# A change to a kernel

A Trainium2 kernel in Tile for eight cores. Each change is traced through the code before it is run; then its result is given, and at the end why.

## The inputs

From the reference program:

~~~python
D_MODEL = 1024
BATCH = 1
SEQ = 1024
DEPTH = 1
GRID_W = 64
CTX_LEN = 256
SSD_HEADS = 16
SSD_HEAD_DIM = 64
SSD_INNER = SSD_HEADS * SSD_HEAD_DIM
SSD_GROUPS = 2
SSD_STATE = 128
SSD_CONV = 5
SSD_CHUNK = 128
SSD_XBC = SSD_INNER + 2 * SSD_GROUPS * SSD_STATE
SSD_COLS = SSD_XBC + 2 * SSD_HEADS
FFT_GROUPS = 4
FFT_GROUP_DIM = 128
FFT_WIDTH = FFT_GROUPS * FFT_GROUP_DIM
GMLP_GROUPS = 4
GMLP_GROUP_DIM = 128
GMLP_WIDTH = GMLP_GROUPS * GMLP_GROUP_DIM
GMLP_CHUNK = 128
N_BRANCH = 3
D_FF = 2816
FFN_CONV = 3
EPS = 1e-6
OFF_DT = SSD_XBC
OFF_Z = SSD_COLS
OFF_FFT = OFF_Z + SSD_INNER
OFF_GMLP = OFF_FFT + FFT_WIDTH
OFF_GATE = OFF_GMLP + 2 * GMLP_WIDTH
IN_COLS = OFF_GATE + N_BRANCH * D_MODEL
IN_SPLIT = (OFF_DT, OFF_Z, OFF_FFT, OFF_GMLP, OFF_GATE)
kernel_name = "hybrid_ssd_fnet_gmlp_convffn_dit"
_first_inputs = setup_float32
_narrow_inputs = setup_float32
~~~

The reference program's inputs, by name, type and shape, before any split over the cores:

~~~text
x: bfloat16 [1, 1024, 1024]
c: bfloat16 [1, 1024]
ctx: bfloat16 [1, 256, 1024]
c_ctx: bfloat16 [1024]
w_mod: bfloat16 [1, 1024, 6144]
b_mod: bfloat16 [1, 6144]
norm1_w: bfloat16 [1, 1024]
w_in: bfloat16 [1, 1024, 7200]
ssd_conv_w: bfloat16 [1, 5, 1536]
ssd_conv_b: bfloat16 [1, 1536]
ssd_a_log: bfloat16 [1, 2, 16]
ssd_dt_bias: bfloat16 [1, 2, 16]
ssd_d: bfloat16 [1, 16]
ssd_norm_w: bfloat16 [1, 1024]
gmlp_w_s: bfloat16 [1, 4, 128, 128]
gmlp_b_s: bfloat16 [1, 4, 128]
w_ssd_o: bfloat16 [1, 1024, 1024]
w_fft_o: bfloat16 [1, 512, 1024]
w_gmlp_o: bfloat16 [1, 512, 1024]
w_out: bfloat16 [1, 1024, 1024]
norm2_w: bfloat16 [1, 1024]
ffn_w_up: bfloat16 [1, 1024, 5632]
ffn_conv_w: bfloat16 [1, 3, 5632]
ffn_conv_b: bfloat16 [1, 5632]
ffn_w_down: bfloat16 [1, 2816, 1024]
final_norm_w: bfloat16 [1024]
~~~

## The kernel

This version passes the check below. Parts that the changes do not touch are left out, as marked.

~~~python
import math
import numpy as np
import ml_dtypes
from concourse import mybir
import concourse.bass as bass
AF = mybir.ActivationFunctionType
OP = mybir.AluOpType
BF = mybir.dt.bfloat16
F32 = mybir.dt.float32
EPS = 1e-6
RG = [list(range(8))]
def input_shard_spec():
# ... lines 13 to 16 left out
def _consts():
    i = np.arange(128)
    k, q = i[:, None], i[None, :]
    ident = (k == q)
    cst = np.concatenate([ident, k <= q, k >= q, np.ones((128, 128)), k > q, k < q], axis=1)
    ang = 2 * np.pi * np.outer(i, i) / 128.0
    s = 1.0 / math.sqrt(128.0)
    dft = np.stack([np.concatenate([np.cos(ang[:, 64 * h:64 * h + 64]), np.sin(ang[:, 64 * h:64 * h + 64])], axis=1)
# ... lines 25 to 29 left out
        a = 2 * np.pi * ((l[:, :, None] * (2 * kk + par)[None, None, :]) % 1024) / 1024.0
        seq[:, :, par, 0, :] = np.cos(a).transpose(1, 0, 2) / 32.0
        seq[:, :, par, 1, :] = -np.sin(a).transpose(1, 0, 2) / 32.0
    b = ml_dtypes.bfloat16
    return cst.astype(np.float32).astype(b), dft.astype(b), seq.reshape(128, 8192).astype(b)
def kernel(tc, ins, outs):
    nc = tc.nc
    V, A, G, T, SY = nc.vector, nc.scalar, nc.gpsimd, nc.tensor, nc.sync
    DEP = mybir.DependencyInfo(mybir.DependencyClass.Sync, mybir.DependencyReason.DATA)
    def gate(load, after):
        if after is not None:
            tc.add_manual_dep(load.ins, after.ins.name, DEP, reason="pace")
        return load
    cst_np, dft_np, seq_np = _consts()
    cst_d = nc.inline_tensor(cst_np, name="cst_tab")
    dft_d = nc.inline_tensor(dft_np, name="dft_tab")
    seq_d = nc.inline_tensor(seq_np, name="seq_tab")
    pid = SY.partition_id()
    pida = A.partition_id()
    def mm(out, lhsT, rhs, start, stop):
        return T.matmul(out, lhsT, rhs, start=start, stop=stop)
    with tc.sbuf_pool(name="P", bufs=1) as P, tc.psum_pool(name="PS", bufs=8) as PP:
        def ps(shape, dt=F32):
            return PP.tile(shape, dt, tag="ps", name="ps")
        w_in = ins["w_in"][0].rearrange("(k p) c -> p k c", p=128)
        cst = P.tile([128, 6, 128], BF, name="cst")
# ... lines 56 to 65 stand in the diff
        fnwb = P.tile([128, 1024], BF, name="fnwb")
        ident = cst[:, 0, :]
        mh = P.tile([128, 2], F32, name="mh")
        V.memset(mh[:], -0.5)
        def rsq(ap):
            G.tensor_tensor(ap, ap, mh[:ap.shape[0], 0:ap.shape[1]], OP.pow)
        WA = P.tile([128, 8, 1024], BF, tag="WA", name="wssd")
# ... lines 73 to 127 stand in the diff
        sm1 = S.tile([128, 16, 2], F32, name="sm1")
        pm = ps([128, 4])
        for t in range(2):
            for k in range(8):
                mm(pm[:, 2 * t:2 * t + 2], wmod1[:, k, t * 128:(t + 1) * 128], sc[:, k, :], k == 0, k == 7)
        V.tensor_copy(sm1i[:], pm[:])
        with tc.collective(replica_groups=RG, shared_outs=[sm1[:]], sems=1) as cc:
# ... lines 135 to 141 stand in the diff
            A.activation(sq[:n, :], src[:n, :], AF.Square, accum_out=ss[:n, :])
            V.tensor_scalar(ss[:n, :], ss[:n, :], 1.0 / 1024, EPS, OP.mult, OP.add)
# ... lines 144 to 180 stand in the diff
            T.transpose(pf[:, k, :], w_f[:, k, :], ident)
        A.copy(w_fT[:], pf[:])
        for h in range(2):
            pw = ps([128, 4, 128])
            for k in range(4):
                mm(pw[:, k, :], w_fT[:, 4 * h + k, :], dftc[:], True, True)
            A.copy(w_tok[:, 4 * h:4 * h + 4, 256:384], pw[:])
        gate(SY.dma_start(out=w_tok[:, :, 384:768], in_=w_in[:, :, bass.ds(4128 + pid * 384, 384)]), last_mod)
        gate(SY.dma_start(out=wmod2[:], in_=wm[:, :, bass.ds(2048 + pid * 512, 512)]), last_mod)
        seqA = [P.tile([128, 2, 2, 2, 512], BF, tag="K20a%d" % h, name="seq%d" % h) for h in range(2)]
        for h in range(2):
            SY.dma_start(out=seqA[h][:], in_=seq_d[:, 4096 * h:4096 * h + 4096].rearrange(
                "p (c a b k) -> p c a b k", c=2, a=2, b=2))
        wsr = S.tile([128, 128], BF, name="wsr")
        gate(SY.dma_start(out=wsr[:], in_=ins["gmlp_w_s"][0][bass.ds(g4, 1), :, :].rearrange("a q s -> (a q) s")), last_mod)
# ... lines 196 to 204 stand in the diff
        pdt = ps([128, 10, 4])
# ... lines 206 to 228 stand in the diff
        eal = S.tile([128, 4], F32, name="eal")
        A.activation(eal[:], hcf[:, 4:8], AF.Exp)
        dtv = S.tile([128, 10, 4], F32, name="dtv")
        V.tensor_tensor(dtv[:], pdt[:], hcf[:, 0:4].unsqueeze(1).to_broadcast([128, 10, 4]), OP.add)
        dte = S.tile([128, 10, 4], F32, name="dte")
        A.activation(dte[:], dtv[:], AF.Abs)
        A.activation(dte[:], dte[:], AF.Exp, scale=-1.0)
        A.activation(dte[:], dte[:], AF.Ln, bias=1.0)
        dt = S.tile([128, 10, 4], F32, name="dt")
        V.scalar_tensor_tensor(dt[:], dtv[:], 0.0, dte[:], OP.max, OP.add)
        la = S.tile([128, 10, 4], F32, name="la")
        V.scalar_tensor_tensor(la[:], dt[:], -1.0, eal[:].unsqueeze(1).to_broadcast([128, 10, 4]), OP.mult, OP.mult)
        lhl = S.tile([128, 2, 40], BF, name="lhl")
        laf = la[:].rearrange("p c j -> p (c j)")
        V.tensor_copy(lhl[:, 0, :], laf)
        V.tensor_tensor(lhl[:, 1, :], laf, lhl[:, 0, :], OP.subtract)
        pcum = ps([128, 5, 40])
        for kd in range(5):
            for b in range(2):
                mm(pcum[:, kd, :], cst[:, kd + 1, :], lhl[:, b, :], b == 0, b == 1)
        E = S.tile([128, 5, 10, 4], F32, name="E")
        A.activation(E[:].rearrange("p a c j -> p a (c j)"), pcum[:], AF.Exp)
        Ein = S.tile([128, 8, 4], F32, name="Ein")
        V.tensor_copy(Ein[:, :, 0:2], E[:, 0, 0:8, 0:2])
        V.tensor_copy(Ein[:, :, 2:4], E[:, 1, 0:8, 2:4])
        idD = S.tile([128, 2, 128], BF, name="idD")
        for h in range(2):
            V.tensor_scalar(idD[:, h, :], ident, hcf[:, 8 + h:9 + h], None, OP.mult)
        sm2i = S.tile([128, 8], F32, name="sm2i")
        sm2 = S.tile([128, 32, 2], F32, name="sm2")
        pm2 = ps([128, 8])
        for t in range(4):
            for k in range(8):
                mm(pm2[:, 2 * t:2 * t + 2], wmod2[:, k, t * 128:(t + 1) * 128], sc[:, k, :], k == 0, k == 7)
        V.tensor_copy(sm2i[:], pm2[:])
        with tc.collective(replica_groups=RG, shared_outs=[sm2[:]], sems=1) as cc:
            inc = cc.remote_dma_broadcast_einops(sm2[:].rearrange("p (r t) v -> p r (t v)", r=8), sm2i[:],
# ... lines 266 to 272 stand in the diff
            for h in range(2):
                gb = S.tile([128, 4, 128], BF, tag="gb", name="gb", bufs=2)
                G.tensor_copy(gb[:], mod2[:, t0 + 4 * h:t0 + 4 * h + 4].unsqueeze(2).to_broadcast([128, 4, 128]))
# ... lines 276 to 282 stand in the diff
            V.tensor_copy(fcp[:, 2 * i:2 * i + 2, :], pfr[:].rearrange("p (a b) -> p a b", a=2))
        sz = S.tile([128, 8, 128], BF, tag="xn128", name="sz")
        uv = S.tile([128, 8, 128], BF, tag="xn32", name="uv")
        Pt = S.tile([128, 8, 128], BF, tag="sq", name="Pt")
        tokmm = []
        for c in range(8):
            pa = ps([128, 384])
            for k in range(8):
                i = mm(pa[:], hlT[:, k, c * 128:(c + 1) * 128], w_tok[:, k, 0:384], k == 0, k == 7)
            tokmm.append(i)
            tz = S.tile([128, 2, 128], F32, tag="tz", name="tz", bufs=2)
# ... lines 294 to 302 stand in the diff
        x_tok = S.tile([128, 10, 128], BF, tag="raw", bufs=2, name="x_tok")
        B_tok = S.tile([128, 10, 128], BF, tag="raw", bufs=2, name="B_tok")
        for src, dst in ((xT, x_tok), (BT, B_tok)):
            for (c0, n) in ((0, 8), (8, 2)):
                pt = ps([128, 8, 128], BF)
# ... lines 308 to 321 stand in the diff
            for q in range(2):
                c = 2 * c2 + q
                mm(pst[:, q, :], B_tok[:, c, :], xw[:, c, :, :].rearrange("p a e -> p (a e)"), True, True)
            A.copy(st[:, 2 * c2:2 * c2 + 2, :, :].rearrange("p c a e -> p c (a e)"), pst[:])
        prev = P.tile([128, 8, 4, 64], BF, tag="K4", name="prev")
        for d, eng, order in ((0, V, [8, 9] + list(range(8))), (1, G, [9, 8] + list(range(7, -1, -1)))):
            cur = None
            for n, c in enumerate(order):
                if c < 8:
                    A.copy(prev[:, c, 2 * d:2 * d + 2, :], cur[:])
                if n == 9:
                    break
                nxt = S.tile([128, 2, 64], F32, tag="S%d" % d, name="Sst", bufs=2)
                if n == 0:
                    eng.tensor_copy(nxt[:], st[:, c, 2 * d:2 * d + 2, :])
                elif d == 0:
                    for h in range(2):
                        eng.scalar_tensor_tensor(nxt[:, h, :], cur[:, h, :], E[:, 2, c, 2 * d + h:2 * d + h + 1],
                                                 st[:, c, 2 * d + h, :], OP.mult, OP.add)
                else:
# ... lines 342 to 353 stand in the diff
            L = S.tile([128, 2, 2, 128], BF, tag="L", name="L", bufs=3)
            A.activation(L[:].rearrange("p d h q -> p d (h q)"), pd[:], AF.Exp)
            pcb = ps([128, 128])
            o = off(c)
            mm(pcb[:], BT[:, o:o + 128], CT[:, o:o + 128], True, True)
            cbm = S.tile([128, 2, 128], BF, tag="cbm", name="cbm", bufs=2)
            V.tensor_tensor(cbm[:], pcb[:].unsqueeze(1).to_broadcast([128, 2, 128]), cst[:, 1:3, :], OP.mult)
            for h in range(2):
                V.tensor_tensor(L[:, :, h, :], L[:, :, h, :], cbm[:], OP.mult)
            py = ps([128, 384])
            for h in range(2):
                yh = py[:, 64 * h:64 * h + 64]
                mm(yh, idD[:, h, :], x_tok[:, c, 64 * h:64 * h + 64], True, False)
                for d in range(2):
                    mm(yh, L[:, d, h, :], xdt[:, c, 2 * d + h, :], False, d == 1)
            mm(py[:, 128:384], CT[:, o:o + 128], prev[:, c, :, :].rearrange("p a e -> p (a e)"), True, True)
            yo = S.tile([128, 4, 64], F32, tag="yo", name="yo", bufs=2)
            V.tensor_tensor(yo[:], py[:, 128:384].rearrange("p (a e) -> p a e", a=4),
                            Ein[:, c, :].unsqueeze(2).to_broadcast([128, 4, 64]), OP.mult)
# ... lines 373 to 379 stand in the diff
        T.transpose(pws[:], wsr[:], ident)
        A.mul(wsT[:], pws[:], 0.25)
        bs = S.tile([128, 1], F32, name="bs")
        V.tensor_scalar(bs[:], prm[:, BS:BS + 1], 0.5, None, OP.mult)
        psg = ps([128, 8, 64])
        mm(psg[:], wsT[:], uv[:, :, 64:128], True, True)
        V.scalar_tensor_tensor(fgsend[1][:], psg[:], bs[:], uv[:, :, 0:64], OP.add, OP.mult)
        Pf = S.tile([128, 2, 4, 128], BF, tag="w_fT", name="Pf")
        V.tensor_tensor(Pf[:, 0, :, :], Pt[:, 0:4, :], Pt[:, 4:8, :], OP.add)
        V.tensor_tensor(Pf[:, 1, :, :], Pt[:, 0:4, :], Pt[:, 4:8, :], OP.subtract)
        yfT = S.tile([64, 512, 2], BF, name="yfT")
        for par in range(2):
            pfy = ps([64, 512])
            n = 0
            for c in range(4):
                for b in range(2):
                    mm(pfy[:], Pf[:, par, c, 64 * b:64 * b + 64], seqA[c // 2][:, c % 2, par, b, :], n == 0, n == 7)
                    n += 1
            A.copy(yfT[:, :, par], pfy[:])
        ptf = ps([128, 8, 64], BF)
        yfv = yfT[:].rearrange("p a b -> p (a b)")
        for c in range(8):
            T.transpose(ptf[:, c, :], yfv[:, c * 128:(c + 1) * 128], ident[:64, :64])
        V.tensor_copy(fgsend[0][:], ptf[:])
        with tc.collective(replica_groups=RG, shared_outs=[f[:] for f in fgrecv], sems=2) as cc:
            for h in (1, 0):
                inc = cc.remote_dma_broadcast_einops(fgrecv[h][:], fgsend[h][:].rearrange("p s f -> p (s f)"),
# ... lines 407 to 413 stand in the diff
            for k in range(8):
                i = mm(pg[:], hlT[:, k, c * 128:(c + 1) * 128], w_tok[:, k, 384:768], k == 0, k == 7)
            gmm.append(i)
            A.activation(gsend[:, c, :], pg[:], AF.Tanh, scale=0.5)
        with tc.collective(replica_groups=RG, shared_outs=[grecv[:]], sems=1) as cc:
# ... lines 419 to 428 stand in the diff
            gate(SY.dma_start(out=WB[:, 4 * h:4 * h + 4, :], in_=wv(("w_fft_o", "w_gmlp_o")[h])), tokmm[1 + h])
# ... lines 430 to 436 stand in the diff
            wup[i] = view
            for s in range(2):
                gate(SY.dma_start(out=view[:, :, s, :], in_=wu[:, :, s, i, :]), after)
        for n, (tag, cnt) in enumerate((("K20a0", 1), ("K20a1", 1), ("K20b", 2), ("K12b", 1), ("K10", 1))):
            t = P.tile([128, cnt, 8, 2, 256], BF, tag=tag, name="wupk%d" % n)
            for q in range(cnt):
                i = [0, 1, 2, 4, 5][n] + q
                load_up(i, t[:, q], None)
# ... lines 445 to 460 stand in the diff
                    p12 = ps([128, 512])
                    for t in range(4):
                        mm(p12[:], fT[:, 4 * b + t, :], WB[:, 4 * b + t, h * 512:(h + 1) * 512], t == 0, t == 3)
                    V.scalar_tensor_tensor((ab, tb)[b][:, h, :], gfl[:, (1 + b) * 1024 + h * 512:(1 + b) * 1024 + h * 512 + 512],
                                           1.0, p12[:], OP.add, OP.mult)
# ... lines 466 to 485 stand in the diff
                p0 = ps([128, 512])
                for t in range(8):
                    mm(p0[:], yT[:, t, :], WA[:, t, h * 512:(h + 1) * 512], t == 0, t == 7)
                V.scalar_tensor_tensor(tb[:, h, :], gfl[:, h * 512:(h + 1) * 512], 1.0, p0[:], OP.add, OP.mult)
                V.tensor_tensor(m[:, h * 512:(h + 1) * 512], tb[:, h, :], ab[:, h, :], OP.add)
# ... lines 491 to 497 stand in the diff
            for h in range(2):
                hs = slice(h * 512, (h + 1) * 512)
# ... lines 500 to 507 stand in the diff
            V.tensor_scalar(r2[:], r2[:], 1.0 / 1024, EPS, OP.mult, OP.add)
            rsq(r2[:])
# ... lines 510 to 522 stand in the diff
                t = P.tile([128, 8, 1024], BF, tag=tag, name="wdn%d" % n)
                for q in range(0, cnt, 2):
                    SY.dma_start(out=t[:, q:q + 2, :], in_=wd[:, i0 + q:i0 + q + 2, :])
# ... lines 526 to 532 stand in the diff
                        for k in range(8):
                            mm(pu[:, s, q, :], wup[i2][:, k, s, q * 128:(q + 1) * 128], h2T[:, k, :], k == 0, k == 7)
                ca = M.tile([128, 2, 2, 128], F32, tag="ca", name="ca", bufs=3)
                for s in range(2):
                    for q in range(2):
                        ti = s * 22 + 2 * i2 + q
                        A.activation(ca[:, s, q, :], pu[:, s, q, :], AF.Identity, bias=fcp[:, 3, ti:ti + 1],
                                     scale=fcp[:, 1, ti:ti + 1])
                        cr = ca[:, s, q, :].rearrange("p (r t) -> p r t", r=2)
                        pr = pu[:, s, q, :].rearrange("p (r t) -> p r t", r=2)
                        V.scalar_tensor_tensor(cr[:, :, 1:64], pr[:, :, 0:63], fcp[:, 0, ti:ti + 1], cr[:, :, 1:64],
                                               OP.mult, OP.add)
                        V.scalar_tensor_tensor(cr[:, :, 0:63], pr[:, :, 1:64], fcp[:, 2, ti:ti + 1], cr[:, :, 0:63],
                                               OP.mult, OP.add)
# ... lines 547 to 556 stand in the diff
                V.tensor_tensor(tb[:, h, :], pdn[h][:], g12b[:, 1, hs], OP.mult)
                V.tensor_tensor(xr[:, hs], xr[:, hs], tb[:, h, :], OP.add)
                A.activation(x2sq[:, hs], xr[:, hs], AF.Square, accum_out=s3[:, h:h + 1])
# ... lines 560 to 566 stand in the diff
                V.scalar_tensor_tensor(fo[:, hs], xr[:, hs], r2[:], fnwb[:, hs], OP.mult, OP.mult)
            with tc.collective(replica_groups=RG, shared_outs=[f[:] for f in fin], sems=2) as cc:
                for h in range(2):
                    inc = cc.remote_dma_broadcast_einops(fin[h][:], fo[:, h * 512:(h + 1) * 512],
                                                         remote_sem=cc.sems[h], repeat="R p f -> S p R f")
                for h in range(2):
                    cc.wait_inc(cc.sems[h], inc, acquire=[fin[h][:]])
            ov = outs[0][0].rearrange("(r p) f -> p r f", r=8)
            for h in range(2):
                SY.dma_start(out=ov[:, :, h * 512:(h + 1) * 512], in_=fin[h][:])
~~~

## The check

Each version is built for the chip and then run in the instruction-level simulator with its race detector on. The run must end, and the outputs must be finite and agree with the reference within bounds. A version can fail by a data race, a semaphore race, a deadlock, NaN or inf, wrong values, a read of memory that it has not written, or a refusal by the build. The simulator fills memory that was never written with NaN and refuses most reads of bytes that still belong to an earlier tile. Tile gives a tile its slot at its first write; tiles of one tag take their slots in the order in which the code first writes them, while other ready work may be reordered; a deadlock over slots is found when the kernel is built.

## Change 1, to the kernel above

~~~diff
--- before.py
+++ after.py
@@ -56,10 +56,12 @@
         x_own = P.tile([128, 1024], BF, name="x_own")
         grecv = P.tile([128, 8, 384], BF, name="grecv")
         fgrecv = [P.tile([128, 8, 64], BF, name="fgrecv%d" % h) for h in range(2)]
-        yrecv = P.tile([128, 8, 128], BF, name="yrecv")
-        prm = P.tile([128, 96], F32, name="prm")
+        yrecv = P.tile([128, 8, 130], BF, name="yrecv")
+        prmA = P.tile([128, 56], F32, name="prmA")
+        prm = P.tile([128, 40], F32, name="prm")
         fcp = P.tile([128, 4, 44], F32, name="fcp")
-        gsn = P.tile([128, 4], F32, name="gsn")
+        own = P.tile([128, 8, 160], BF, tag="own", name="own")
+        ab = P.tile([128, 2, 512], F32, name="ab")
         A2 = P.tile([128, 8], F32, name="A2")
         SH2 = P.tile([128, 8], F32, name="SH2")
         g12b = P.tile([128, 2, 1024], BF, name="g12b")
@@ -73,55 +75,51 @@
         WB = P.tile([128, 8, 1024], BF, tag="WB", name="wfg")
         WC = P.tile([128, 8, 1024], BF, tag="WC", name="wout")
         hlT = P.tile([128, 8, 1280], BF, tag="K20b", name="hlT")
-        ev = [P.tile([128, 8, 4, 160], BF, tag="K20a%d" % h, name="ev%d" % h) for h in range(2)]
+        ev = [P.tile([128, 2, 8, 2, 160], BF, tag="K20a%d" % h, name="ev%d" % h) for h in range(2)]
         wmod1 = P.tile([128, 8, 256], BF, tag="K4", name="wmod1")
         wmod2 = P.tile([128, 8, 512], BF, tag="K10", name="wmod2")
         w_tok = P.tile([128, 8, 768], BF, tag="K12b", name="w_tok")
         S_ctx = tc.sbuf_pool(name="S", bufs=1)
         S = S_ctx.__enter__()
+        pre = S.tile([128, 1], F32, name="pre")
+        A.activation(pre[:], mh[:, 0:1], AF.Silu)
+        grp = pid // 4
+        g4 = pid // 2
+        offs = [pid * 128, 1024 + grp * 128, 1280 + grp * 128]
         cv = S.tile([128, 2, 8], BF, name="cv")
         A.dma_start(out=cv[:, 0, :], in_=ins["c"][0].rearrange("(p k) -> p k", p=128))
         A.dma_start(out=cv[:, 1, :], in_=ins["c_ctx"].rearrange("(p k) -> p k", p=128))
+        cstr = cst_d[:, :].rearrange("p (a b) -> p a b", a=6)
+        A.dma_start(out=cst[:, 0, :], in_=cstr[:, 0, :])
+        prowA = S.tile([56, 128], BF, name="prowA")
+        A.dma_start(out=prowA[0:8, :], in_=ins["norm1_w"][0].rearrange("(a b) -> a b", b=128))
+        A.dma_start(out=prowA[8:56, :], in_=ins["b_mod"][0].rearrange("(a b) -> a b", b=128))
         wm = ins["w_mod"][0].rearrange("(p k) c -> p k c", p=128)
         SY.dma_start(out=x_own[:], in_=ins["x"][0])
-        c_own = S.tile([32, 1024], BF, tag="c_own", name="c_own")
+        c_own = P.tile([32, 1024], BF, tag="c_own", name="c_own")
         SY.dma_start(out=c_own[:], in_=ins["ctx"][0])
-        SY.dma_start(out=cst[:], in_=cst_d[:, :].rearrange("p (a b) -> p a b", a=6))
         SY.dma_start(out=wmod1[:], in_=wm[:, :, bass.ds(pid * 256, 256)])
-        prow = S.tile([96, 128], BF, name="prow")
-        V.memset(prow[:], 0.0)
-        A.dma_start(out=prow[0:8, :], in_=ins["norm1_w"][0].rearrange("(a b) -> a b", b=128))
-        A.dma_start(out=prow[8:16, :], in_=ins["norm2_w"][0].rearrange("(a b) -> a b", b=128))
-        A.dma_start(out=prow[16:64, :], in_=ins["b_mod"][0].rearrange("(a b) -> a b", b=128))
-        A.dma_start(out=prow[64:72, :], in_=ins["ssd_norm_w"][0].rearrange("(a b) -> a b", b=128))
-        grp = pid // 4
-        g4 = pid // 2
+        w_xbc = P.tile([128, 8, 3, 128], BF, tag="wx", name="w_xbc")
+        SY.dma_start(out=w_xbc[:, :, 2, :], in_=w_in[:, :, bass.ds(offs[2], 128)])
+        w_dt = S.tile([128, 8, 2, 2], BF, name="w_dt")
+        for d in range(2):
+            SY.dma_start(out=w_dt[:, :, d, :], in_=w_in[:, :, bass.ds(1536 + 16 * d + pid * 2, 2)])
+        prow = S.tile([40, 128], BF, name="prow")
+        SY.dma_start(out=cst[:, 1:6, :], in_=cstr[:, 1:6, :])
+        SY.dma_start(out=prow[0:8, :], in_=ins["norm2_w"][0].rearrange("(a b) -> a b", b=128))
+        SY.dma_start(out=prow[8:16, :], in_=ins["ssd_norm_w"][0].rearrange("(a b) -> a b", b=128))
         cw = ins["ssd_conv_w"][0]
         cbv = ins["ssd_conv_b"]
-        offs = [pid * 128, 1024 + grp * 128, 1280 + grp * 128]
-        for j in range(3):
-            SY.dma_start(out=prow[72 + 5 * j:77 + 5 * j, :], in_=cw[:, bass.ds(offs[j], 128)])
-            SY.dma_start(out=prow[87 + j:88 + j, :], in_=cbv[:, bass.ds(offs[j], 128)])
-        SY.dma_start(out=prow[90:91, :], in_=ins["gmlp_b_s"][0][bass.ds(g4, 1), :])
+        for j in (2, 0, 1):
+            SY.dma_start(out=prow[16 + 5 * j:21 + 5 * j, :], in_=cw[:, bass.ds(offs[j], 128)])
+            SY.dma_start(out=prow[31 + j:32 + j, :], in_=cbv[:, bass.ds(offs[j], 128)])
+        SY.dma_start(out=prow[34:35, :], in_=ins["gmlp_b_s"][0][bass.ds(g4, 1), :])
         hc = S.tile([128, 10], BF, name="hc")
         SY.dma_start(out=hc[:, 0:4].rearrange("p (a b) -> p a b", a=2),
                      in_=ins["ssd_dt_bias"][0][:, bass.ds(pid * 2, 2)].partition_broadcast(128))
         SY.dma_start(out=hc[:, 4:8].rearrange("p (a b) -> p a b", a=2),
                      in_=ins["ssd_a_log"][0][:, bass.ds(pid * 2, 2)].partition_broadcast(128))
         SY.dma_start(out=hc[:, 8:10], in_=ins["ssd_d"][0][bass.ds(pid * 2, 2)].partition_broadcast(128))
-        w_xbc = S.tile([128, 8, 3, 128], BF, tag="wx", name="w_xbc")
-        for j in range(3):
-            SY.dma_start(out=w_xbc[:, :, j, :], in_=w_in[:, :, bass.ds(offs[j], 128)])
-        w_dt = S.tile([128, 8, 2, 2], BF, name="w_dt")
-        for d in range(2):
-            SY.dma_start(out=w_dt[:, :, d, :], in_=w_in[:, :, bass.ds(1536 + 16 * d + pid * 2, 2)])
-        w_f = S.tile([128, 8, 128], BF, tag="acc", name="w_f")
-        SY.dma_start(out=w_f[:], in_=w_in[:, :, bass.ds(2592 + g4 * 128, 128)])
-        dftc = S.tile([128, 128], BF, name="dftc")
-        SY.dma_start(out=dftc[:], in_=dft_d[bass.ds(pid, 1), :, :].rearrange("a p c -> (a p) c"))
-        SY.dma_start(out=w_tok[:, :, 0:128], in_=w_in[:, :, bass.ds(1568 + pid * 128, 128)])
-        SY.dma_start(out=w_tok[:, :, 128:192], in_=w_in[:, :, bass.ds(3104 + pid * 64, 64)])
-        SY.dma_start(out=w_tok[:, :, 192:256], in_=w_in[:, :, bass.ds(3616 + pid * 64, 64)])
         sc = S.tile([128, 8, 2], BF, name="silc")
         A.activation(sc[:].rearrange("p k v -> p v k"), cv[:], AF.Silu)
         sm1i = S.tile([128, 4], F32, name="sm1i")
@@ -135,7 +133,6 @@
             inc = cc.remote_dma_broadcast_einops(sm1[:].rearrange("p (r t) v -> p r (t v)", r=8), sm1i[:],
                                                  remote_sem=cc.sems[0], repeat="R p f -> S p R f")
             cc.wait_inc(cc.sems[0], inc, acquire=[sm1[:]])
-        own = S.tile([128, 8, 160], BF, name="own")
         for src, n, o in ((x_own, 128, 0), (c_own, 32, 128)):
             sq = S.tile([128, 1024], BF, tag="sq", name="sq")
             ss = S.tile([128, 1], F32, tag="ss%d" % n, name="ss")
@@ -144,37 +141,64 @@
             rsq(ss[:n, :])
             xn = S.tile([128, 1024], BF, tag="xn%d" % n, name="xn")
             V.tensor_scalar(xn[:n, :], src[:n, :], ss[:n, :], None, OP.mult)
-            pt = ps([128, 8, 128], BF)
-            for k in range(8):
-                T.transpose(pt[:, k, 0:n], xn[:n, k * 128:(k + 1) * 128], ident[:n, :n])
-            if n == 128:
-                V.tensor_copy(own[:, :, o:o + n], pt[:, :, 0:n])
-            else:
-                A.copy(own[:, :, o:o + n], pt[:, :, 0:n])
-        with tc.collective(replica_groups=RG, shared_outs=[e[:] for e in ev], sems=2) as cc:
-            for h in range(2):
+            for h in range(2):
+                pt = ps([128, 4, 128], BF)
+                for k in range(4):
+                    T.transpose(pt[:, k, 0:n], xn[:n, (4 * h + k) * 128:(4 * h + k + 1) * 128], ident[:n, :n])
+                if n == 128 and h == 0:
+                    V.tensor_copy(own[:, 4 * h:4 * h + 4, o:o + n], pt[:, :, 0:n])
+                else:
+                    A.copy(own[:, 4 * h:4 * h + 4, o:o + n], pt[:, :, 0:n])
+        with tc.collective(replica_groups=RG, shared_outs=[e[:] for e in ev], sems=4) as cc:
+            for h in range(4):
                 inc = cc.remote_dma_broadcast_einops(
-                    ev[h][:].rearrange("p r k t -> p r (k t)"),
-                    own[:, 4 * h:4 * h + 4, :].rearrange("p k t -> p (k t)"),
+                    ev[h // 2][:, h % 2].rearrange("p r k t -> p r (k t)"),
+                    own[:, 2 * h:2 * h + 2, :].rearrange("p k t -> p (k t)"),
                     remote_sem=cc.sems[h], repeat="R p f -> S p R f")
-            for h in range(2):
-                cc.wait_inc(cc.sems[h], inc, acquire=[ev[h][:]])
-        ptp = ps([128, 96], BF)
-        T.transpose(ptp[:], prow[:], ident[:96, :96])
-        V.tensor_copy(prm[:], ptp[:])
-        NW1, NW2, BM, SNW, CW, CB, BS = 0, 8, 16, 64, 72, 87, 90
+            for h in range(4):
+                cc.wait_inc(cc.sems[h], inc, acquire=[ev[h // 2][:, h % 2]])
+        ownf = own[:].rearrange("p k t -> p (k t)")
+        warm = ps([128, 512])
+        for i in range(22):
+            mm(warm[:], own[:, 0, 0:128], ownf[:, 0:512], True, True)
+        ptp = ps([128, 56], BF)
+        T.transpose(ptp[:], prowA[:], ident[:56, :56])
+        V.tensor_copy(prmA[:], ptp[:])
+        NW1, BM = 0, 8
         mod1 = S.tile([128, 16, 2], F32, name="mod1")
-        V.tensor_tensor(mod1[:], sm1[:], prm[:, BM:BM + 16].unsqueeze(2).to_broadcast([128, 16, 2]), OP.add)
+        V.tensor_tensor(mod1[:], sm1[:], prmA[:, BM:BM + 16].unsqueeze(2).to_broadcast([128, 16, 2]), OP.add)
         A1 = S.tile([128, 8, 2], F32, name="A1")
         V.scalar_tensor_tensor(A1[:], mod1[:, 8:16, :], 1.0,
-                               prm[:, NW1:NW1 + 8].unsqueeze(2).to_broadcast([128, 8, 2]), OP.add, OP.mult)
-        last_mod = None
+                               prmA[:, NW1:NW1 + 8].unsqueeze(2).to_broadcast([128, 8, 2]), OP.add, OP.mult)
+        first_mod = None
         for k in range(8):
-            e = ev[k // 4]
-            last_mod = V.tensor_scalar(hlT[:, k, 0:1024].rearrange("p (r t) -> p r t", r=8), e[:, :, k % 4, 0:128],
-                                       A1[:, k, 0:1], mod1[:, k, 0:1], OP.mult, OP.add)
-            V.tensor_scalar(hlT[:, k, 1024:1280].rearrange("p (r t) -> p r t", r=8), e[:, :, k % 4, 128:160],
+            e = ev[k // 4][:, (k // 2) % 2]
+            lat_o = hlT[:, k, 0:1024].rearrange("p (r t) -> p r t", r=8)
+            if k % 4 == 3:
+                A.activation(lat_o, e[:, :, k % 2, 0:128], AF.Identity, bias=mod1[:, k, 0:1], scale=A1[:, k, 0:1])
+            else:
+                i = V.tensor_scalar(lat_o, e[:, :, k % 2, 0:128], A1[:, k, 0:1], mod1[:, k, 0:1], OP.mult, OP.add)
+                first_mod = first_mod or i
+            G.tensor_scalar(hlT[:, k, 1024:1280].rearrange("p (r t) -> p r t", r=8), e[:, :, k % 2, 128:160],
                             A1[:, k, 1:2], mod1[:, k, 1:2], OP.mult, OP.add)
+        ptp2 = ps([128, 40], BF)
+        T.transpose(ptp2[:, 0:35], prow[0:35, :], ident[:35, :35])
+        V.tensor_copy(prm[:, 0:35], ptp2[:, 0:35])
+        NW2, SNW, CW, CB, BS = 0, 8, 16, 31, 34
+        dg = S.tile([128, 2, 5, 128], BF, name="dg")
+        for j in range(2):
+            for t in range(5):
+                (V if t < 3 else G).tensor_scalar(dg[:, j, t, :], ident, prm[:, CW + 5 * j + t:CW + 5 * j + t + 1], None, OP.mult)
+        last_mod = first_mod
+        for j in (0, 1):
+            gate(SY.dma_start(out=w_xbc[:, :, j, :], in_=w_in[:, :, bass.ds(offs[j], 128)]), first_mod)
+        w_f = S.tile([128, 8, 128], BF, tag="acc", name="w_f")
+        gate(SY.dma_start(out=w_f[:], in_=w_in[:, :, bass.ds(2592 + g4 * 128, 128)]), first_mod)
+        dftc = S.tile([128, 128], BF, name="dftc")
+        gate(SY.dma_start(out=dftc[:], in_=dft_d[bass.ds(pid, 1), :, :].rearrange("a p c -> (a p) c")), first_mod)
+        gate(SY.dma_start(out=w_tok[:, :, 0:128], in_=w_in[:, :, bass.ds(1568 + pid * 128, 128)]), first_mod)
+        gate(SY.dma_start(out=w_tok[:, :, 128:192], in_=w_in[:, :, bass.ds(3104 + pid * 64, 64)]), first_mod)
+        gate(SY.dma_start(out=w_tok[:, :, 192:256], in_=w_in[:, :, bass.ds(3616 + pid * 64, 64)]), first_mod)
         w_fT = S.tile([128, 8, 128], BF, tag="w_fT", name="w_fT")
         pf = ps([128, 8, 128], BF)
         for k in range(8):
@@ -196,9 +220,9 @@
         frow = [S.tile([88, 128], BF, name="frow%d" % i) for i in range(2)]
         fw = ins["ffn_conv_w"][0].rearrange("j (a b) -> j a b", b=128)
         for j in range(3):
-            gate(A.dma_start(out=frow[j // 2][44 * (j % 2):44 * (j % 2) + 44, :], in_=fw[j]), last_mod)
-        gate(A.dma_start(out=frow[1][44:88, :], in_=ins["ffn_conv_b"][0].rearrange("(a b) -> a b", b=128)), last_mod)
-        gate(A.dma_start(out=fnwb[:], in_=ins["final_norm_w"][:].partition_broadcast(128)), last_mod)
+            gate(SY.dma_start(out=frow[j // 2][44 * (j % 2):44 * (j % 2) + 44, :], in_=fw[j]), last_mod)
+        gate(SY.dma_start(out=frow[1][44:88, :], in_=ins["ffn_conv_b"][0].rearrange("(a b) -> a b", b=128)), last_mod)
+        gate(SY.dma_start(out=fnwb[:], in_=ins["final_norm_w"][:].partition_broadcast(128)), last_mod)
         cT = [S.tile([128, 1284], BF, name="cT%d" % j) for j in range(3)]
         def off(c):
             return c * 128 if c < 8 else 1028 + (c - 8) * 128
@@ -206,23 +230,33 @@
         for c in range(10):
             for k in range(8):
                 mm(pdt[:, c, :], hlT[:, k, c * 128:(c + 1) * 128], w_dt[:, k, :, :].rearrange("p a b -> p (a b)"), k == 0, k == 7)
-        for j in range(3):
+        for j in (2, 0, 1):
             raw = S.tile([128, 1288], BF, tag="raw", name="raw", bufs=2)
             V.memset(raw[:, 0:2], 0.0)
             V.memset(raw[:, 1026:1030], 0.0)
             V.memset(raw[:, 1286:1288], 0.0)
-            for (t0, n, o) in ((0, 512, 2), (512, 512, 514), (1024, 256, 1030)):
+            for n3, (t0, n, o) in enumerate(((0, 512, 2), (512, 512, 514), (1024, 256, 1030))):
                 pr = ps([128, 512])
                 for k in range(8):
                     mm(pr[:, :n], w_xbc[:, k, j, :], hlT[:, k, t0:t0 + n], k == 0, k == 7)
-                A.copy(raw[:, o:o + n], pr[:, :n])
-            acc = S.tile([128, 1284], F32, tag="acc", name="acc")
-            V.tensor_scalar(acc[:], raw[:, 0:1284], prm[:, CW + 5 * j:CW + 5 * j + 1], prm[:, CB + j:CB + j + 1],
-                            OP.mult, OP.add)
-            for t in range(1, 5):
-                V.scalar_tensor_tensor(acc[:], raw[:, t:t + 1284], prm[:, CW + 5 * j + t:CW + 5 * j + t + 1], acc[:],
-                                       OP.mult, OP.add)
-            A.activation(cT[j][:], acc[:], AF.Silu)
+                if n3 == 0:
+                    V.tensor_copy(raw[:, o:o + n], pr[:, :n])
+                else:
+                    A.copy(raw[:, o:o + n], pr[:, :n])
+            cb = prm[:, CB + j:CB + j + 1]
+            if j == 2:
+                acc = S.tile([128, 1284], F32, tag="acc", name="acc")
+                V.tensor_scalar(acc[:], raw[:, 0:1284], prm[:, CW + 5 * j:CW + 5 * j + 1], cb, OP.mult, OP.add)
+                for t in range(1, 5):
+                    V.scalar_tensor_tensor(acc[:], raw[:, t:t + 1284], prm[:, CW + 5 * j + t:CW + 5 * j + t + 1], acc[:],
+                                           OP.mult, OP.add)
+                A.activation(cT[j][:], acc[:], AF.Silu)
+            else:
+                for (t0, n) in ((0, 512), (512, 512), (1028, 256)):
+                    pc = ps([128, 512])
+                    for t in range(5):
+                        mm(pc[:, :n], dg[:, j, t, :], raw[:, t0 + t:t0 + t + n], t == 0, t == 4)
+                    A.activation(cT[j][:, t0:t0 + n], pc[:, :n], AF.Silu, bias=cb)
         xT, BT, CT = cT
         hcf = S.tile([128, 10], F32, name="hcf")
         V.tensor_copy(hcf[:], hc[:])
@@ -266,7 +300,7 @@
                                                  remote_sem=cc.sems[0], repeat="R p f -> S p R f")
             cc.wait_inc(cc.sems[0], inc, acquire=[sm2[:]])
         mod2 = S.tile([128, 32], F32, name="mod2")
-        V.tensor_tensor(mod2[:], sm2[:, :, 0], prm[:, BM + 16:BM + 48], OP.add)
+        V.tensor_tensor(mod2[:], sm2[:, :, 0], prmA[:, BM + 16:BM + 48], OP.add)
         V.scalar_tensor_tensor(A2[:], mod2[:, 16:24], 1.0, prm[:, NW2:NW2 + 8], OP.add, OP.mult)
         V.tensor_copy(SH2[:], mod2[:, 8:16])
         for gi, t0 in ((0, 0), (1, 24)):
@@ -276,7 +310,7 @@
                 pg = ps([128, 4, 128])
                 for k in range(4):
                     mm(pg[:, k, :], gb[:, k, :], ident, True, True)
-                A.copy(g12b[:, gi, h * 512:(h + 1) * 512], pg[:].rearrange("p a b -> p (a b)"))
+                A.mul(g12b[:, gi, h * 512:(h + 1) * 512], pg[:].rearrange("p a b -> p (a b)"), (0.5, 1.0)[gi])
         for i in range(2):
             pfr = ps([128, 88], BF)
             T.transpose(pfr[:], frow[i][:], ident[:88, :88])
@@ -294,9 +328,8 @@
             x2 = S.tile([128, 128], F32, tag="x2", name="x2", bufs=2)
             A.copy(Pt[:, c, :], pa[:, 256:384])
             A.activation(tz[:, 0, :], pa[:, 0:128], AF.Tanh, scale=0.5)
-            A.activation(x2[:], pa[:, 128:256], AF.Square)
-            V.tensor_scalar(x2[:], x2[:], 0.044715, 1.0, OP.mult, OP.add)
-            V.tensor_tensor(x2[:], x2[:], pa[:, 128:256], OP.mult)
+            A.activation(x2[:], pa[:, 128:256], AF.Square, scale=math.sqrt(0.044715))
+            V.scalar_tensor_tensor(x2[:], x2[:], 1.0, pa[:, 128:256], OP.add, OP.mult)
             A.activation(tz[:, 1, :], x2[:], AF.Tanh, scale=math.sqrt(2 / math.pi))
             V.scalar_tensor_tensor(sz[:, c, :], tz[:, 0, :], 1.0, pa[:, 0:128], OP.add, OP.mult)
             V.scalar_tensor_tensor(uv[:, c, :], tz[:, 1, :], 1.0, pa[:, 128:256], OP.add, OP.mult)
@@ -308,14 +341,18 @@
                 for c in range(n):
                     T.transpose(pt[:, c, :], src[:, off(c0 + c):off(c0 + c) + 128], ident)
                 V.tensor_copy(dst[:, c0:c0 + n, :], pt[:, 0:n, :])
-        xdt = P.tile([128, 10, 4, 64], BF, tag="K10", name="xdt")
+        xdt = P.tile([128, 8, 4, 64], BF, tag="K10", name="xdt")
         xw = S.tile([128, 10, 4, 64], BF, name="xw")
+        wE = S.tile([128, 10, 4], F32, name="wE")
         for d in range(2):
-            o4 = xdt[:, :, 2 * d:2 * d + 2, :]
-            V.tensor_tensor(o4, x_tok[:].rearrange("p c (h e) -> p c h e", h=2),
-                            dt[:, :, 2 * d:2 * d + 2].unsqueeze(3).to_broadcast([128, 10, 2, 64]), OP.mult)
-            V.tensor_tensor(xw[:, :, 2 * d:2 * d + 2, :], o4,
-                            E[:, 3 + d, :, 2 * d:2 * d + 2].unsqueeze(3).to_broadcast([128, 10, 2, 64]), OP.mult)
+            V.tensor_tensor(wE[:, :, 2 * d:2 * d + 2], E[:, 3 + d, :, 2 * d:2 * d + 2], dt[:, :, 2 * d:2 * d + 2], OP.mult)
+        xt4 = x_tok[:].rearrange("p c (h e) -> p c h e", h=2)
+        for d in range(2):
+            V.tensor_tensor(xw[:, :, 2 * d:2 * d + 2, :], xt4,
+                            wE[:, :, 2 * d:2 * d + 2].unsqueeze(3).to_broadcast([128, 10, 2, 64]), OP.mult)
+        for d in range(2):
+            G.tensor_tensor(xdt[:, :, 2 * d:2 * d + 2, :], xt4[:, 0:8],
+                            dt[:, 0:8, 2 * d:2 * d + 2].unsqueeze(3).to_broadcast([128, 8, 2, 64]), OP.mult)
         st = S.tile([128, 10, 4, 64], BF, tag="acc", name="st")
         for c2 in range(5):
             pst = ps([128, 2, 256])
@@ -342,12 +379,13 @@
                     eng.tensor_tensor(nxt[:], cur[:], E[:, 2, c, 2 * d:2 * d + 2].unsqueeze(2).to_broadcast([128, 2, 64]), OP.mult)
                     eng.tensor_tensor(nxt[:], nxt[:], st[:, c, 2 * d:2 * d + 2, :], OP.add)
                 cur = nxt
-        ysend = S.tile([128, 8, 128], BF, tag="c_own", name="ysend")
+        ysend = P.tile([128, 8, 130], BF, tag="c_own", name="ysend")
+        yssq = S.tile([128, 8], F32, name="yssq")
         for c in range(8):
             R = S.tile([128, 2, 2, 128], BF, tag="R", name="R", bufs=3)
             for d in range(2):
                 for h in range(2):
-                    V.tensor_scalar(R[:, d, h, :], cst[:, 1 + d, :], la[:, c, 2 * d + h:2 * d + h + 1], None, OP.mult)
+                    G.tensor_scalar(R[:, d, h, :], cst[:, 1 + d, :], la[:, c, 2 * d + h:2 * d + h + 1], None, OP.mult)
             pd = ps([128, 2, 256])
             for d in range(2):
                 mm(pd[:, d, :], cst[:, 4 + d, :], R[:, d, :, :].rearrange("p h q -> p (h q)"), True, True)
@@ -373,7 +411,14 @@
             yy = S.tile([128, 128], F32, tag="yy", name="yy", bufs=2)
             V.tensor_tensor(yy[:], yo[:, 0:2, :].rearrange("p a e -> p (a e)"), yo[:, 2:4, :].rearrange("p a e -> p (a e)"), OP.add)
             V.tensor_tensor(yy[:], yy[:], py[:, 0:128], OP.add)
-            V.tensor_tensor(ysend[:, c, :], yy[:], sz[:, c, :], OP.mult)
+            V.tensor_tensor(ysend[:, c, 0:128], yy[:], sz[:, c, :], OP.mult)
+            A.activation(yy[:], ysend[:, c, 0:128], AF.Square, accum_out=yssq[:, c:c + 1])
+        V.tensor_copy(ysend[:, :, 128], yssq[:])
+        V.tensor_tensor(ysend[:, :, 129], yssq[:], ysend[:, :, 128], OP.subtract)
+        with tc.collective(replica_groups=RG, shared_outs=[yrecv[:]], sems=1) as cc:
+            inc = cc.remote_dma_broadcast_einops(yrecv[:], ysend[:].rearrange("p s f -> p (s f)"),
+                                                 remote_sem=cc.sems[0], rearrange="R p (S f) -> S p R f")
+            cc.wait_inc(cc.sems[0], inc, acquire=[yrecv[:]])
         fgsend = [S.tile([128, 8, 64], BF, name="fgsend%d" % h) for h in range(2)]
         wsT = S.tile([128, 128], BF, name="wsT")
         pws = ps([128, 128], BF)
@@ -407,7 +452,7 @@
                                                      remote_sem=cc.sems[h], rearrange="R p (S f) -> S p R f")
             for h in (1, 0):
                 cc.wait_inc(cc.sems[h], inc, acquire=[fgrecv[h][:]])
-        gsend = S.tile([128, 8, 384], BF, tag="wx", name="gsend")
+        gsend = P.tile([128, 8, 384], BF, tag="wx", name="gsend")
         gmm = []
         for c in range(8):
             pg = ps([128, 384])
@@ -419,10 +464,6 @@
             inc = cc.remote_dma_broadcast_einops(grecv[:], gsend[:].rearrange("p s f -> p (s f)"),
                                                  remote_sem=cc.sems[0], rearrange="R p (S f) -> S p R f")
             cc.wait_inc(cc.sems[0], inc, acquire=[grecv[:]])
-        with tc.collective(replica_groups=RG, shared_outs=[yrecv[:]], sems=1) as cc:
-            inc = cc.remote_dma_broadcast_einops(yrecv[:], ysend[:].rearrange("p s f -> p (s f)"),
-                                                 remote_sem=cc.sems[0], rearrange="R p (S f) -> S p R f")
-            cc.wait_inc(cc.sems[0], inc, acquire=[yrecv[:]])
         def wv(name, p=128):
             return ins[name][0].rearrange("(k p) c -> p k c", p=p)
         for h in range(2):
@@ -430,7 +471,9 @@
         for h in range(2):
             gate(SY.dma_start(out=WA[:, 4 * h:4 * h + 4, :], in_=wv("w_ssd_o")[:, 4 * h:4 * h + 4, :]), tokmm[4 + h])
         for h in range(2):
-            gate(SY.dma_start(out=WC[:, 4 * h:4 * h + 4, :], in_=wv("w_out")[:, 4 * h:4 * h + 4, :]), gmm[h])
+            gate(SY.dma_start(out=WC[:, 4 * h:4 * h + 4, :], in_=wv("w_out")[:, 4 * h:4 * h + 4, :]), tokmm[6 + h])
+        for k in range(8):
+            G.tensor_tensor(WC[:, k, :], WC[:, k, :], g12b[:, 0, :], OP.mult)
         wu = ins["ffn_w_up"][0].rearrange("(k p) (s i c) -> p k s i c", p=128, s=2, c=256)
         wup = [None] * 11
         def load_up(i, view, after):
@@ -445,16 +488,15 @@
         S_ctx.__exit__(None, None, None)
         with tc.sbuf_pool(name="M", bufs=1, reuse_waits="tile") as M:
             for i in range(6, 11):
-                t = M.tile([128, 8, 2, 256], BF, tag="wm", bufs=4, name="wupm%d" % i)
+                t = M.tile([128, 8, 2, 256], BF, tag="wm", bufs=3, name="wupm%d" % i)
                 load_up(i, t[:], None)
-            fT = M.tile([128, 8, 128], BF, name="fT")
+            fT = P.tile([128, 8, 128], BF, tag="own", name="fT")
             ptm = ps([128, 8, 128], BF)
             for h in range(2):
                 for t in range(4):
                     T.transpose(ptm[:, 4 * h + t, :], fgrecv[h][:, 2 * t:2 * t + 2, :].rearrange("p a b -> p (a b)"), ident)
             V.tensor_copy(fT[:], ptm[:])
             gfl = grecv[:].rearrange("p r f -> p (r f)")
-            ab = M.tile([128, 2, 512], F32, name="ab")
             tb = M.tile([128, 2, 512], F32, name="tb")
             for h in range(2):
                 for b in range(2):
@@ -466,20 +508,19 @@
                 G.tensor_tensor(ab[:, h, :], ab[:, h, :], tb[:, h, :], OP.add)
             yss = M.tile([128, 2], F32, name="yss")
             yn = M.tile([128, 1024], BF, tag="yn", name="yn")
-            yfl = yrecv[:].rearrange("p r f -> p (r f)")
-            for g in range(2):
-                A.activation(yn[:, g * 512:(g + 1) * 512], yfl[:, g * 512:(g + 1) * 512], AF.Square,
-                             accum_out=yss[:, g:g + 1])
+            V.reduce_sum(yss[:], yrecv[:].rearrange("p (g r) f -> p g r f", g=2)[:, :, :, 128:130], axis=mybir.AxisListType.XY)
             V.tensor_scalar(yss[:], yss[:], 1.0 / 2048, EPS, OP.mult, OP.add)
             rsq(yss[:])
             for g in range(2):
-                V.tensor_scalar(yn[:, g * 512:(g + 1) * 512], yfl[:, g * 512:(g + 1) * 512], yss[:, g:g + 1], 0.5,
-                                OP.mult, OP.mult)
+                V.tensor_scalar(yn[:, g * 512:(g + 1) * 512].rearrange("p (r f) -> p r f", r=4),
+                                yrecv[:, 4 * g:4 * g + 4, 0:128], yss[:, g:g + 1], 0.5, OP.mult, OP.mult)
             yT = M.tile([128, 8, 128], BF, name="yT")
-            pty = ps([128, 8, 128], BF)
-            for t in range(8):
-                T.transpose(pty[:, t, :], yn[:, t * 128:(t + 1) * 128], ident)
-            V.tensor_tensor(yT[:], pty[:], prm[:, SNW:SNW + 8].unsqueeze(2).to_broadcast([128, 8, 128]), OP.mult)
+            for g in range(2):
+                pty = ps([128, 4, 128], BF)
+                for t in range(4):
+                    T.transpose(pty[:, t, :], yn[:, (4 * g + t) * 128:(4 * g + t + 1) * 128], ident)
+                V.tensor_tensor(yT[:, 4 * g:4 * g + 4, :], pty[:],
+                                prm[:, SNW + 4 * g:SNW + 4 * g + 4].unsqueeze(2).to_broadcast([128, 4, 128]), OP.mult)
             m = M.tile([128, 1024], BF, tag="m", name="m")
             mT = M.tile([128, 8, 128], BF, name="mT")
             for h in range(2):
@@ -491,7 +532,7 @@
                 ptq = ps([128, 4, 128], BF)
                 for t in range(4):
                     T.transpose(ptq[:, t, :], m[:, (4 * h + t) * 128:(4 * h + t + 1) * 128], ident)
-                A.mul(mT[:, 4 * h:4 * h + 4, :], ptq[:], 0.5)
+                A.copy(mT[:, 4 * h:4 * h + 4, :], ptq[:])
             xr = M.tile([128, 1024], F32, name="xr")
             x2sq = M.tile([128, 1024], BF, tag="yn", name="x2sq")
             s2 = M.tile([128, 2], F32, name="s2")
@@ -500,8 +541,7 @@
                 po = ps([128, 512])
                 for t in range(8):
                     mm(po[:], mT[:, t, :], WC[:, t, hs], t == 0, t == 7)
-                V.tensor_tensor(xr[:, hs], po[:], g12b[:, 0, hs], OP.mult)
-                V.tensor_tensor(xr[:, hs], xr[:, hs], x_own[:, hs], OP.add)
+                V.tensor_tensor(xr[:, hs], po[:], x_own[:, hs], OP.add)
                 A.activation(x2sq[:, hs], xr[:, hs], AF.Square, accum_out=s2[:, h:h + 1])
             r2 = M.tile([128, 1], F32, name="r2")
             V.tensor_tensor(r2[:], s2[:, 0:1], s2[:, 1:2], OP.add)
@@ -510,13 +550,16 @@
             xn2 = M.tile([128, 1024], BF, tag="m", name="xn2")
             V.tensor_scalar(xn2[:], xr[:], r2[:], None, OP.mult)
             h2T = M.tile([128, 8, 128], BF, name="h2T")
-            pth = ps([128, 8, 128], BF)
+            pths = [ps([128, 4, 128], BF) for _ in range(2)]
             for t in range(8):
-                T.transpose(pth[:, t, :], xn2[:, t * 128:(t + 1) * 128], ident)
+                pth = pths[t % 2][:, t // 2:t // 2 + 1, :]
+                T.transpose(pth[:, 0, :], xn2[:, t * 128:(t + 1) * 128], ident)
+            for t in range(8):
+                pth = pths[t % 2][:, t // 2:t // 2 + 1, :]
                 if t % 2 == 0:
-                    V.tensor_scalar(h2T[:, t, :], pth[:, t, :], A2[:, t:t + 1], SH2[:, t:t + 1], OP.mult, OP.add)
+                    V.tensor_scalar(h2T[:, t, :], pth[:, 0, :], A2[:, t:t + 1], SH2[:, t:t + 1], OP.mult, OP.add)
                 else:
-                    A.activation(h2T[:, t, :], pth[:, t, :], AF.Identity, bias=SH2[:, t:t + 1], scale=A2[:, t:t + 1])
+                    A.activation(h2T[:, t, :], pth[:, 0, :], AF.Identity, bias=SH2[:, t:t + 1], scale=A2[:, t:t + 1])
             wd = ins["ffn_w_down"][0].rearrange("(i p) c -> p i c", p=128)
             wdn = []
             for n, (tag, i0, cnt) in enumerate((("WB", 0, 8), ("WA", 8, 8), ("WC", 16, 6))):
@@ -526,7 +569,7 @@
                 wdn += [t[:, q, :] for q in range(cnt)]
             gT = M.tile([128, 22, 128], BF, name="gT")
             pdn = [ps([128, 512]) for _ in range(2)]
-            for i2 in range(11):
+            def up(i2):
                 pu = ps([128, 2, 2, 128])
                 for s in range(2):
                     for q in range(2):
@@ -547,10 +590,17 @@
                 sa = M.tile([128, 2, 128], F32, tag="sa", name="sa", bufs=2)
                 A.activation(sa[:], ca[:, 0, :, :], AF.Silu)
                 G.tensor_tensor(gT[:, 2 * i2:2 * i2 + 2, :], sa[:], ca[:, 1, :, :], OP.mult)
+            def down(i2):
                 for q in range(2):
                     i = 2 * i2 + q
                     for h in range(2):
                         mm(pdn[h][:], gT[:, i, :], wdn[i][:, h * 512:(h + 1) * 512], i == 0, i == 21)
+            for i2 in range(11):
+                up(i2)
+                if i2 >= 2:
+                    down(i2 - 2)
+            down(9)
+            down(10)
             s3 = M.tile([128, 2], F32, name="s3")
             for h in range(2):
                 hs = slice(h * 512, (h + 1) * 512)
@@ -560,7 +610,7 @@
             V.tensor_tensor(r2[:], s3[:, 0:1], s3[:, 1:2], OP.add)
             V.tensor_scalar(r2[:], r2[:], 1.0 / 1024, EPS, OP.mult, OP.add)
             rsq(r2[:])
-            fo = M.tile([128, 1024], BF, name="fo")
+            fo = M.tile([128, 1024], BF, tag="yn", name="fo")
             fin = [P.tile([128, 8, 512], BF, tag="K20a%d" % h, name="fin%d" % h) for h in range(2)]
             for h in range(2):
                 hs = slice(h * 512, (h + 1) * 512)
~~~

### Trace

1. Hunks in order.
 - P tiles: `yrecv` 130 wide, `prm` split into `prmA` (56) and `prm` (40), `gsn` gone, `own` and `ab` moved to P.
 - Loads: `ev` becomes [128,2,8,2,160], `c_own` and `w_xbc` go to P tags "c_own" and "wx", `prowA`/`prow` are split, and `cst` comes in two DMAs.
 - Broadcast of `own` in four parts with `sems=4`; `own` transposed in halves; 22 `warm` matmuls; `hlT` work shared by V, A and G; `dg` added; loads gated on `first_mod`.
 - Convolution order (2, 0, 1), with j = 0, 1 on the TensorE.
 - `prmA` for `mod2`; 0.5 folded into `g12b`; GELU polynomial; `xdt`/`xw`/`wE`; R on G.
 - `ysend` 130 wide with `yssq`; y exchange moved earlier; `gsend` in P; `WC` multiplied by `g12b`.
 - M pool: "wm" bufs 3, `fT` in "own", statistics from `yrecv`, split `pty`, split `pths`, `up`/`down` skew, `fo` in "yn".

2. Parameter rows. `prowA`: 0:8 norm1, 8:56 b_mod (48 rows), so BM=8; `mod1` reads columns 8:24 and `mod2` 24:56. `prow`: 0:8, 8:16, conv rows 16:31 for the three j, biases 31:34, gmlp bias 34. All 35 rows are written; the transpose reads `prow[0:35, :]`, and `prm[:, 0:35]` is written. The highest column read is BS=34, so losing the memset exposes no unwritten byte. Nothing printed reads `gsn`.

3. `cst`. Plane 0 comes from the A queue, planes 1:6 from SY. `ident` readers depend on plane 0, `pcum`, `cbm` and R on the rest; Tile tracks both DMAs as writers.

4. `ev` indexing. Part h sends `own[:, 2h:2h+2, :]` into `ev[h//2][:, h%2]`, 320 elements per rank. Consumer k=0: ev[0], half 0, slot 0. k=3: ev[0], half 1, slot 1, on A. k=7: ev[1], half 1, slot 1. Each matches k = 2h + slot, and each half is in an `acquire`. `first_mod` is set at k=0 on V. G reads only SBUF here, and G has no PSUM access to violate.

5. `own` and `warm`. Both column ranges of `own` (0:128 and 128:160) are written before `ownf[:, 0:512]` is read. `warm` is never read; its bank goes back after the 22nd matmul. `fT` takes the "own" slot far later, after the send and matmul reads of `own`, which Tile counts as accessors.

6. Does gating form a cycle on "acc"? First writes run `w_f`, `acc` (j=2 only), `st`. `w_f` loads after `first_mod`, is read by the `pf` transposes, which precede the convolution on the TensorE. `first_mod` needs the broadcast, which needs neither `w_f` nor `w_xbc`. No cycle. The j=2 slice of `w_xbc` is loaded ungated, the others gated, and all three are written before use.

7. Convolution on the TensorE. `dg[:, j, t, :]` is ident times a tap; the taps came in as bf16, so no rounding is added. Windows: t0=0 reads raw 0..515; t0=512 reads up to 1027; t0=1028 reads 1028..1287, the last column of `raw`. Output columns 1024..1027 of cT[0], cT[1] stay unwritten. `off(c)` gives 0..1023 and 1028..1283, so no reader touches them. CT is written whole. Bias goes through the Silu activation.

8. GELU: Square with scale sqrt(0.044715) gives 0.044715x², then (·+1)x. Same value. One PSUM operand only in the `scalar_tensor_tensor`.

9. `xw` is x·(E·dt), as before. `xdt` has 8 chunks and its reader uses c in 0..7; `xw` keeps 10 for `pst`. G's operands are all SBUF.

10. y statistics. Each c writes `ysend[:, c, 0:128]`, then `yssq[:, c:c+1]`. Columns 128 and 129 hold the bf16 high part and the remainder. The exchange sends 8×130=1040 per partition, `yrecv` is [128,8,130]. The reduce view is [128,2,4,2], summed over XY to [128,2] in fp32. Group 0 is ranks 0..3, as the old 512 columns were. 1/2048 and 0.5 are unchanged.

11. `WC`·`g12b[:,0,:]`: g12b row 0 now holds 0.5·g1 on every partition, scaling output columns; `mT` drops its 0.5 and `xr` drops the multiply. Equal algebra, one extra bf16 rounding. The G writes follow the load and precede `po` by tracked dependence.

12. Space, within reach of the limit, so in bytes. P: cst 1536, x_own 2048, grecv 6144, fgrecv 2048, yrecv 2080, prmA+prm 384, fcp 704, own 2560, ab 4096, A2+SH2 64, g12b 4096, fnwb 2048, mh 8, WA/WB/WC 49152, K20b 20480, K20a 20480, K4 4096, K10 8192, K12b 12288, c_own 2080, wx 6144: 150728. S: sq, xn128, xn32 6144; dg 2560; acc 5136; w_fT 2048; cT 7704; raw 5152; gb 2048; tz 2048; x2 1024; xw 5120; scan states 2048; R and L 6144; cbm 1024; yo 2048; yy 1024; fgsend 2048; yfT 2048; E 800; the small ones about 4400: about 60570. Total about 211300, with 32-byte padding about 211650, against 208 KiB = 212992. The Trainium skill gives that usable figure as approximate; the margin is about 1.3 KB. M: wm 24576, tb 4096, yn, yT, m, mT, h2T 10240, xr 4096, gT 5632, ca 6144, sa 2048, small 128: 56960, which fits beside P.

13. "wm" with 3 slots: could SY lock up? Loads 6, 7, 8 take slots; load 9 waits for `up(6)`, load 10 for `up(7)`. On the TensorE `down(0)` precedes `up(6)` and needs `wdn[0]`, whose DMA stands after load 9 in code. Strict code order on SY would be a cycle. But load 9 is not ready, the `wdn` loads have other tags ("WB", "WA", "WC") and become ready when `p12`, `p0`, `po` are done, and Tile may order ready work ahead of it. Loads of one tag keep their own order. Not closed by force, but no cycle is compelled.

14. Skew. The loop runs up(0), up(1), up(2), down(0), ..., up(10), down(8), then down(9), down(10). All 22 rows are accumulated, start at i=0, stop at i=21. The pdn tiles are first written after three pu tiles; two of eight banks are held and pu recycles six. gT slices are written before each `down`.

15. `pths`: even t in one bank read by V, odd t in the other read by A, so the two engines never share a bank. The `own` halves have one reader each. `fo` follows `yn` and `x2sq` on "yn", after the last `x2sq` write.

16. Weighing: indices, rows and algebra agree, and no unordered access was found. The riskiest items are the SBUF total, closed by about 1.3 KB, and the "wm" wait, opened by the separate tags of the `wdn` tiles. For new accesses the riskiest is the unwritten gap in cT, closed by `return c * 128 if c < 8 else 1028 + (c - 8) * 128`. A pass is expected.

Verdict before the run: it passes the check (chance of passing: 80 in 100).

### Result

The version passed the check.

## Why change 1 passed

A near version produced NaN or inf:

~~~text
concourse.bass_interp.WorkerFailure: Worker process crashed during simulation: 5 (exit code 1)
Worker 5 raised bass_rust.NonfiniteError: ysend_977 has 1 nan elements, 0.006009615384615385%
~~~

From that version to this one:

~~~diff
--- before.py
+++ after.py
@@ -414,5 +414,6 @@
             V.tensor_tensor(ysend[:, c, 0:128], yy[:], sz[:, c, :], OP.mult)
             A.activation(yy[:], ysend[:, c, 0:128], AF.Square, accum_out=yssq[:, c:c + 1])
-        V.tensor_copy(ysend[:].rearrange("p c f -> p (c f)").bitcast(F32).rearrange("p (c f) -> p c f", c=8)[:, :, 64], yssq[:])
+        V.tensor_copy(ysend[:, :, 128], yssq[:])
+        V.tensor_tensor(ysend[:, :, 129], yssq[:], ysend[:, :, 128], OP.subtract)
         with tc.collective(replica_groups=RG, shared_outs=[yrecv[:]], sems=1) as cc:
             inc = cc.remote_dma_broadcast_einops(yrecv[:], ysend[:].rearrange("p s f -> p (s f)"),
@@ -508,6 +509,5 @@
             yss = M.tile([128, 2], F32, name="yss")
             yn = M.tile([128, 1024], BF, tag="yn", name="yn")
-            yfb = yrecv[:].rearrange("p r f -> p (r f)").bitcast(F32).rearrange("p (g r f) -> p g r f", g=2, r=4)
-            V.reduce_sum(yss[:], yfb[:, :, :, 64], axis=mybir.AxisListType.X)
+            V.reduce_sum(yss[:], yrecv[:].rearrange("p (g r) f -> p g r f", g=2)[:, :, :, 128:130], axis=mybir.AxisListType.XY)
             V.tensor_scalar(yss[:], yss[:], 1.0 / 2048, EPS, OP.mult, OP.add)
             rsq(yss[:])
~~~

The change could most easily have broken at the two extra columns of `ysend`. They carry an fp32 sum of squares through a bf16 tile. The passing kernel keeps both halves as real bf16 numbers: `V.tensor_copy(ysend[:, :, 128], yssq[:])` stores the rounded sum, and `V.tensor_tensor(ysend[:, :, 129], yssq[:], ysend[:, :, 128], OP.subtract)` stores the remainder. `V.reduce_sum(yss[:], yrecv[:]...[:, :, :, 128:130], axis=mybir.AxisListType.XY)` adds them again in fp32, four ranks per group.

The near version wrote the fp32 bits of `yssq` over that pair through `bitcast(F32)`. Its low 16 bits are arbitrary. Read as bf16 they are a NaN when all eight exponent bits are set and the fraction is not zero: 254 of 65536 patterns, about 0.39%.

The message counts 1 NaN as 0.006009615384615385%, so 16640 elements, which is 128 × 130: one destination's slice of `ysend`. With 128 low halves in such a slice, about 0.5 NaN is expected. The message does not name the element, but the lines that differ leave only a low half: columns 0:128 are written alike in both versions, and a non-finite high half would mean a non-finite sum, which the passing version would also have stored in column 128.

The rule, that bf16 elements must be finite as bf16, comes from the message. A plain copy would move the bits unchanged, so harm on the chip is doubtful; not run.

The trace in hindsight. The forecast was right. Step 10 decided the riskiest place: "Columns 128 and 129 hold the bf16 high part and the remainder". It did not say that the alternative, raw fp32 bits, can read as NaN, and step 16 named the gap in `cT` instead.

Recounted: P 150728 bytes, S about 60570, M 56960; 1040 elements sent per partition; three "wm" slots for five loads.

The result settles two doubts. The total of step 12, which rests on an approximate limit, fits. The "wm" wait of step 13, left open on how Tile orders `SY`, makes no deadlock: the build found none.

To carry over. When fp32 statistics ride in spare columns of a bf16 tile, check that each 16-bit half is a finite bf16 number; a rounded value plus its remainder is, while raw fp32 bits viewed through `bitcast(F32)` need not be.
